# A change to a kernel

A Trainium2 kernel in raw Bass. Each change is traced through the code before it is run; then its result is given, and at the end why.

## The inputs

From the reference program:

~~~python
D_MODEL = 1024
BATCH = 1
SEQ = 512
DEPTH = 1
DEC_BATCH = 8
DEC_SEQ = 8
PAST_LEN = 4096
PAGE_SIZE = 128
M_HEADS = 4
M_DK = D_MODEL // 8
M_DV = D_MODEL // M_HEADS
G_HEADS = 4
G_DK = D_MODEL // 8
G_DV = D_MODEL // G_HEADS
G_RANK = 16
G_TAU = 16.0
D_FF = 2688
CONV_W = 3
PLE_DIM = 256
CHUNK = 64
EPS = 1e-6
MQK_W = M_HEADS * M_DK
MV_W = M_HEADS * M_DV
GK_W = G_HEADS * G_DK
GV_W = G_HEADS * G_DV
IN_SIZES = [MQK_W, MQK_W, MV_W, M_HEADS, M_HEADS, MV_W,
            GK_W, GK_W, GV_W, G_RANK, GV_W,
            D_MODEL, D_MODEL]
N_IN = sum(IN_SIZES)
SPLIT_IDX = [int(v) for v in np.cumsum(IN_SIZES)[:-1]]
kernel_name = "mlstm_gla_gated_hybrid_step"
_drawn_inputs = setup_inputs
def setup_inputs(seed: int = 0) -> dict:
    key = jax.random.key(seed)
    ks = iter(jax.random.split(key, 40))
    def nrm(shape, scale):
        return jax.random.normal(next(ks), shape, jnp.float32) * scale
    def gain(shape):
        return 1.0 + nrm(shape, 0.05)
    d = {}
    d['x_prompt'] = nrm((BATCH, SEQ, D_MODEL), 1.0)
    d['x_sample'] = nrm((DEC_BATCH, DEC_SEQ, D_MODEL), 1.0)
    d['state_mlstm_C'] = nrm((DEPTH, DEC_BATCH, M_HEADS, M_DK, M_DV), 0.05)
    d['state_mlstm_n'] = nrm((DEPTH, DEC_BATCH, M_HEADS, M_DK), 0.5)
    d['state_mlstm_m'] = nrm((DEPTH, DEC_BATCH, M_HEADS), 1.0)
    d['state_gla_S'] = nrm((DEPTH, DEC_BATCH, G_HEADS, G_DK, G_DV), 0.1)
    d['state_ffn_conv'] = nrm((DEPTH, DEC_BATCH, CONV_W - 1, D_FF), 1.0)
    d['p_prompt'] = nrm((DEPTH, BATCH, SEQ, PLE_DIM), 1.0)
    d['p_sample'] = nrm((DEPTH, DEC_BATCH, DEC_SEQ, PLE_DIM), 1.0)
    d['norm_mix_g'] = gain((DEPTH, D_MODEL))
    d['w_in'] = nrm((DEPTH, D_MODEL, N_IN), D_MODEL ** -0.5)
    d['b_mi'] = nrm((DEPTH, M_HEADS), 0.1)
    d['b_mf'] = jnp.linspace(3.0, 6.0, M_HEADS, dtype=jnp.float32)[None, :] + nrm((DEPTH, M_HEADS), 0.1)
    d['g_mnorm'] = gain((DEPTH, MV_W))
    d['w_lr2'] = nrm((DEPTH, G_RANK, GK_W), G_RANK ** -0.5)
    d['b_lr2'] = nrm((DEPTH, GK_W), 0.1)
    d['g_gnorm'] = gain((DEPTH, GV_W))
    d['w_pa'] = nrm((DEPTH, MV_W, D_MODEL), MV_W ** -0.5)
    d['w_pb'] = nrm((DEPTH, GV_W, D_MODEL), GV_W ** -0.5)
    d['w_o'] = nrm((DEPTH, D_MODEL, D_MODEL), 0.5 * D_MODEL ** -0.5)
    d['norm_ffn_g'] = gain((DEPTH, D_MODEL))
    d['w_up'] = nrm((DEPTH, D_MODEL, 2 * D_FF), D_MODEL ** -0.5)
    d['conv_w'] = nrm((DEPTH, CONV_W, D_FF), CONV_W ** -0.5)
    d['conv_b'] = nrm((DEPTH, D_FF), 0.02)
    d['w_down'] = nrm((DEPTH, D_FF, D_MODEL), 0.5 * D_FF ** -0.5)
    d['norm_ple_g'] = gain((DEPTH, D_MODEL))
    d['w_ple_gate'] = nrm((DEPTH, D_MODEL, D_MODEL), D_MODEL ** -0.5)
    d['w_ple_proj'] = nrm((DEPTH, PLE_DIM, D_MODEL), 0.5 * PLE_DIM ** -0.5)
    d['final_norm_g'] = gain((D_MODEL,))
    return d
def setup_inputs(seed=0):
    import zlib
    import numpy as np
    out = dict(_drawn_inputs(seed))
    spreads = {}
    factors = {'g_mnorm': 7.476, 'g_gnorm': 6.989, 'conv_b': 8.0, 'norm_ple_g': 133.857}
    for name, (base, spread) in spreads.items():
        noise = np.random.default_rng([zlib.crc32(name.encode()), seed]).standard_normal(out[name].shape)
        drawn = base * np.exp(spread * noise) if base else spread * noise
        out[name] = __import__('jax').numpy.asarray(drawn.astype(out[name].dtype))
    for name, factor in factors.items():
        out[name] = (out[name] * factor).astype(out[name].dtype)
    return out
~~~

## The kernel

This version passes the check below. Parts that the changes do not touch are left out, as marked.

~~~python
from contextlib import ExitStack
import numpy as np
import concourse.bass as bass
from concourse import mybir
F32 = mybir.dt.float32
F32R = mybir.dt.float32r
I8 = mybir.dt.int8
ALU = mybir.AluOpType
ACT = mybir.ActivationFunctionType
P = 128
D = 1024
KT = D // P
TP, NB, LS = 512, 8, 8
TS = NB * LS
T = TP + TS
HALF = T // 2
H = 4
DK, DV = 128, 256
L = 128
NC = TP // L
FF = 2688
FT = FF // P
PLE = 256
PK = PLE // P
RANK = 16
TAU = 16.0
EPS = 1e-6
NY_POOL = 3
NGT = 4
IDLE_PRODUCTS = 7
V_BY_VECTOR = {"mv": (1, 3), "gv": (0, 1, 3)}
UW = 2048
NORM_MIX, NORM_M, NORM_G, NORM_FFN, NORM_PLE, NORM_OUT = range(6)
PROMPT_LEVELS = [64, 32, 16, 8, 4, 2, 1]
SAMPLE_LEVELS = [4, 2, 1]
ZMO, ZGG, ZGA, ZGB = 0, 8, 16, 24
def chunk_span(c):
    return (c * L, L) if c < NC else (TP, TS)
def plan():
    units = [("misc", 0)]
    units += [("mq", i) for i in range(2)] + [("mk", i) for i in range(2)] + [("mv", i) for i in range(4)]
    units += [("gq", i) for i in range(2)] + [("gk", i) for i in range(2)] + [("gv", i) for i in range(4)]
    units += [(n, i) for n in ("mo", "gg", "ga", "gb") for i in range(4)]
    units += [(n, i) for n in ("pa", "pb", "wo") for i in range(4)]
# ... lines 45 to 48 left out
    def lo(u):
        if u >= 1 and u + 1 < len(units) and units[u + 1] != ("pgate", 4):
            sched.append(("lo", u + 1))
    def unit(kind, i, after=None, before=()):
        u = at[(kind, i)]
        sched.append(("unit", u))
        late = {"mv": 1, "gv": 1, "up": -1, "down": -1, "pproj": 4, "pgate": -1}.get(kind, 0)
        if late < 0:
            lo(u)
        sched.extend(before)
        for n in range(2 if kind == "pgate" else len(tiles_of(kind, i))):
            sched.append(("tile", u, n))
            sched.extend((after or {}).get(n, ()))
            if n == late:
                lo(u)
    def units_of(kind, n, after):
        for i in range(n):
            unit(kind, i, {0: after.get(2 * i, ()), 1: after.get(2 * i + 1, ())})
    unit("misc", 0)
    sched += [("rsum", 0), ("rspread", 0), ("misc_scale",)]
    units_of("mq", 2, {0: [("rows", 0)], 1: [("rows", 1)]})
    units_of("mk", 2, {0: [("rows", 2)], 2: [("rows", 3)]})
    for i in range(4):
        unit("mv", i, {2: [("m1", 0)]} if i == 3 else None)
    units_of("gq", 2, {n: [("m2", n), ("m1", n + 1), *([("tnorm", "m", n // 2)] if n % 2 else [])] for n in range(NC)})
    units_of("gk", 2, {0: [("hpre", "m", 0)], 1: [("hout", "m", 0), ("tnorm", "m", 2)],
                       2: [("hk", "m", 0, 0)], 3: [("hk", "m", 0, 1), ("la", 0)]})
    unit("gv", 0, {1: [("la_scan", 0)], 2: [("hk", "m", 0, 2)], 4: [("hk", "m", 0, 3), ("la", 1)]})
    unit("gv", 1, {0: [("sload", 1)], 2: [("la_scan", 1)], 3: [("hpre", "m", 1)], 4: [("hout", "m", 1), ("la", 2)]})
    unit("gv", 2, {0: [("hk", "m", 1, 0)], 2: [("hk", "m", 1, 1), ("la_scan", 2)],
                   4: [("hk", "m", 1, 2), ("la", 3)]})
    unit("gv", 3, {0: [("hk", "m", 1, 3)], 2: [("la_scan", 3)], 4: [("gpre", 0), ("lpre", 0, 0)]})
    for c in range(NC):
        units_of_gate = {
            0: [("gkt", c), ("lev", c, 0), ("lpre", c, 1)],
            1: [("lev", c, 1), ("lpre", c, 2), ("tnorm", *(("g", c - 1) if c else ("m", 3)))],
            2: [("lev", c, 2), ("lpre", c, 3)],
            3: [("lev", c, 3), ("gout", c), ("gpre", c + 1), ("lpre", c + 1, 0)],
        }
        kind, i = ("mo", 2 * c) if c < 2 else ("gg", 2 * c - 4)
        unit(kind, i, {n: units_of_gate[n] for n in range(2)})
        unit(kind, i + 1, {n: units_of_gate[2 + n] for n in range(2)})
    units_of("ga", 4, {0: [("gkt", NC), ("lev", NC, 0), ("lpre", NC, 1), ("sload", 2)],
                       1: [("lev", NC, 1), ("gload",), ("tnorm", "m", NC)],
                       2: [("bt", "m", 0), ("hpre", "g", 0)],
                       3: [("bt", "m", 1), ("hout", "g", 0)],
                       4: [("hk", "g", 0, 0)], 5: [("hk", "g", 0, 1), ("tnorm", "g", NC - 1)],
                       6: [("hk", "g", 0, 2)], 7: [("hk", "g", 0, 3)]})
    units_of("gb", 4, {0: [("bt", "m", 2), ("sload", 3), ("hpre", "g", 1)],
                       1: [("bt", "m", 3), ("hout", "g", 1)],
                       2: [("hk", "g", 1, 0)], 3: [("hk", "g", 1, 1), ("tnorm", "g", NC)],
                       4: [("hk", "g", 1, 2)], 5: [("hk", "g", 1, 3)],
                       6: [("bt", "m", 4), ("bt", "m", 5)], 7: [("bt", "m", 6), ("bt", "m", 7)]})
    units_of("pa", 4, {n: [("bt", "g", n)] for n in range(KT)})
    units_of("pb", 4, {})
    units_of("wo", 4, {})
    for i in range(FT):
        unit("up", i, before=(("rsum", 1), ("rspread", 1)) if i == 0 else ())
    for i in range(2 * KT):
        unit("down", i)
    unit("pproj", 0, {KT - 2: [("rsum", 2)]}, )
    out = {10: [("rsum", 3)], 12: [("rspread", 3), ("yout", 0), ("yout", 1)], 13: [("yout", 2)],
           15: [("yout", n) for n in range(3, 5)]}
    for i in range(4):
        unit("pgate", i, {n: out.get(2 * i + n, ()) for n in range(2)}, before=(("rspread", 2),) if i == 0 else ())
    for i in (2, 3):
        for n in (2, 3):
            g = 2 * i + n + 2
            sched.append(("tile", at[("pgate", i)], n))
            sched.extend(out.get(g, ()))
        if i == 2:
# ... lines 120 to 124 left out
MID = {("mq", 0, 0): {KT: ("rsum", 0)}, ("mq", 0, 1): {4: ("rspread", 0)},
       ("up", 0, 0): {KT - 1: ("rsum", 1)}, ("up", 0, 1): {4: ("rspread", 1)},
       ("pgate", 0, 0): {KT: ("rspread", 2)}}
SPANS = [(2 * L, T), (0, 2 * L)]
X_PIECES = [(0, 1), (1, 2), (2, 4), (4, 6), (6, 8)]
PLE_ORDER = [(0, n) for n in range(KT)] + [(1, (n + 4) % KT) for n in range(KT)]
def chunks_of(n):
    return {3: (2, 3, 4), 4: (0, 1)}.get(n, tuple(range(NC + 1)))
def levels_of(c, g):
    return (PROMPT_LEVELS if c < NC else SAMPLE_LEVELS)[2 * g:2 * g + 2]
# ... lines 135 to 165 left out
def build(nc, ins, outs):
# ... lines 167 to 184 left out
    zs = nc.dram_tensor("gate_scratch", [32, P, T], F32).ap()
    hs = nc.dram_tensor("residual_scratch", [KT, P, T], F32).ap()
    with ExitStack() as ctx:
        base = 16512
        where = [base]
        def at(name, shape, dt, offset):
            return nc.alloc_sbuf_tensor_at(name, shape, dt, offset=offset)
        def put(name, shape, dt=F32):
            n = int(np.prod(shape[1:])) * (1 if dt == I8 else 4)
            t = at(name, shape, dt, where[0])
            where[0] += (n + 31) // 32 * 32
            return t
        ident = put("ident", [P, P])
        ones = put("ones", [P, P])
# ... lines 199 to 211 left out
        CONVST = where[0]
# ... lines 213 to 217 left out
        X = where[0]
# ... lines 219 to 221 left out
        VM = X + 36864
        vm = at("vm", [P, NC + 1, H, DV + 1], F32, VM)
        xT = at("xT", fm, F32, VM)
        VG = VM + 20576
# ... lines 226 to 232 left out
        r32 = at("r32", [P, 2, T], F32, VG + 8224 + 4608)
        QM = VG + 20480
        mq = at("mq", [P, H, T], F32, QM)
        mk = at("mk", [P, H, T], F32, QM + 9216)
# ... lines 237 to 242 left out
        QG = QM + 18432
        gq = at("gq", [P, H, T], F32, QG)
        gk = at("gk", [P, H, T], F32, QG + 9216)
        rowt = [at(f"rowt{i}", [H, T], F32, QG + 2304 * i) for i in range(8)]
        ROW_LI, ROW_XF, ROW_LF, ROW_B, ROW_M, ROW_D0, ROW_D1, ROW_T = range(8)
        ST = QG + 18432
        st = [at(f"st{i}", [P, NB, DV + 1], F32, ST + 8224 * i) for i in range(2)]
# ... lines 250 to 257 left out
        QB = G0 + 8192
# ... lines 259 to 264 left out
        MK = QB + 6400 + 1056
# ... lines 266 to 269 left out
        SM = MK + 6912
# ... lines 271 to 294 left out
        FS = X + 36864 + 2 * FT * T * 4
        GW = 2 + TP + NB * (2 + LS)
# ... lines 297 to 316 left out
        ps = ctx.enter_context(nc.psum_tensor("ps", [P, 2, 2, 512], F32))
        aux = ctx.enter_context(nc.psum_tensor("aux", [P, 4, 512], F32))
        def sem(name):
            return ctx.enter_context(nc.semaphore(name))
        def sems(name, n):
            return [sem(f"{name}{i}") for i in range(n)]
        raw_in = sems("raw_in", 2)
# ... lines 324 to 328 left out
        aux_ready = sem("aux_ready")
# ... lines 330 to 334 left out
        gains_in = sem("gains_in")
        x_in = sems("x_in", len(X_PIECES))
        dve_step = sem("dve_step")
        act_step = sem("act_step")
# ... lines 339 to 355 left out
        r32_in = sem("r32_in")
        fm_ready = sem("fm_ready")
        v_ready = sem("v_ready")
        vlow_in = sem("vlow_in")
        p_pre = sem("p_pre")
        p_exp = sem("p_exp")
        qt_ready = sem("qt_ready")
        kt_ready = sem("kt_ready")
        at_ready = sem("at_ready")
        c_ready = sem("c_ready")
        s_ready = sem("s_ready")
        kv_go = sem("kv_go")
        kv_hi = sem("kv_hi")
        blk_ready = sem("blk_ready")
        st_in = sems("st_in", 2)
        st_n = sem("st_n")
        st_new = sem("st_new")
        st_out = sems("st_out", 2)
        cp_out = sem("cp_out")
        out_done = sem("out_done")
        h_out = sem("h_out")
        la_abs = sem("la_abs")
        la_ln = sem("la_ln")
        cum_ready = sem("cum_ready")
        g_go = sem("g_go")
        eb_ready = sem("eb_ready")
        kd_sub = sem("kd_sub")
        kd_exp = sem("kd_exp")
        kf_ready = sem("kf_ready")
        xl_sub = sem("xl_sub")
        xl_exp = sem("xl_exp")
        xl_ready = sem("xl_ready")
        stg_full = sem("stg_full")
        stg_out = sems("stg_out", 2)
        tn_pre = sem("tn_pre")
        tn_root = sem("tn_root")
        tn_done = sem("tn_done")
        gt_in = sems("gt_in", NGT)
        gt_sig = sem("gt_sig")
        gt_used = sem("gt_used")
# ... lines 396 to 401 left out
        mg_lo = sem("mg_lo")
        xr_in = sems("xr_in", 2)
        h_pre = sem("h_pre")
        c_hi = sem("c_hi")
        c_lo = sem("c_lo")
        hs_out = sems("hs_out", 2)
        ff_g = sem("ff_g")
        ff_cv = sem("ff_cv")
# ... lines 410 to 431 left out
        def two(ap):
            return ap.rearrange("p (a b) -> p a b", a=2)
        def tile(t):
            return ps[:, t % 2, :, 0:HALF]
        def bcast(ap, n, where_):
            shape = list(ap.shape)
            return ap.unsqueeze(where_).broadcast_to(shape[:where_] + [n] + shape[where_:])
        def f32(ap):
            return ap.bitcast(F32)
        def pair_no(which, p):
            return 2 * (which == "g") + p
        ST_LOADED = [16, 80, 96, 160]
        def hm_of(x, k):
            return x[k // 4][:, k % 4, :]
        def both_of(k):
            x, k0 = both[0 if k < 4 else 1 if k < 6 else 2]
            return x[:, k - k0, :]
        def half_of(e):
            return slice(TS * e, TS * (e + 1))
# ... lines 451 to 461 left out
        def xl_buffer(c, g, n):
            return (xl01[:, 0], xl01[:, 1], xl2[:, 0], xl3[:, 0])[2 * (g % 2) + n]
        @block.sync
        def _(sp):
            sp.dma_start(gains[:, :, :], ins["gains"]).then_inc(gains_in, 16)
            for u, (kind, i) in enumerate(units):
                s = u % 2
                if (kind, i) == ("ga", 0):
                    sp.wait_ge(tile_ready, tiles_until[units.index(("gv", 3))])
                    sp.dma_start(convst[:, :, :, :], ins["convst"]).then_inc(convst_in, 16)
                if (kind, i) == ("mv", 2):
                    sp.wait_ge(aux_ready, job_at[("rows", 3)] + 3)
                    for h in range(H):
                        for k, x in enumerate((r1, ri)):
                            sp.dma_start(r32[32 * h:32 * h + 1, k, :], x[h:h + 1, :]).then_inc(r32_in, 16)
                if u == 1:
                    sp.wait_ge(x_in[3], 16)
# ... lines 479 to 483 left out
                else:
                    src = {"pa": "w_pa", "pb": "w_pb", "wo": "w_o", "up": "w_up", "pproj": "w_pproj",
                           "pgate": "w_pgate", "down": "w_down"}.get(kind, "w_in")
                    if src == "w_in":
# ... lines 488 to 490 left out
                        if u == 1:
                            sp.dma_start(ident[:, :], ins["ident"]).then_inc(ident_in, 16)
                            for n, dst in (("cmask", cmaskf[:, :, :]), ("nmask", nmask[:, :, :]),
                                           ("sel", sel[:, :, :]), ("bmask", bmask[:, :]), ("convw", convw[:, :, :]),
                                           ("convb", convb[:, :]), ("blr", blr[:, :]), ("bgate", bgate[:, :]),
                                           ("m0", m0[:, :]), ("wlr", wlr[:, :]), ("nst", nst[:, :, :])):
                                sp.dma_start(dst, ins[n]).then_inc(const_in, 16)
                    elif kind == "down":
                        a, b = (0, 11 * P) if i % 2 == 0 else (11 * P, FF)
# ... lines 500 to 506 left out
        NCONST = 11 * 16
        def raw_count(u):
            return 16 * (u // 2 + 1)
        def width(u):
            kind, i = units[u]
            if kind == "misc":
                return KT * P
            if kind == "down":
                return 11 * P if i % 2 == 0 else 10 * P
            return UW
        def used(eng, u):
            kind, i = units[u]
            if kind == "down" and i % 2 == 0:
                eng.wait_ge(half_done, i // 2 + 1)
            else:
                eng.wait_ge(tile_ready, tiles_until[u])
        @block.gpsimd
        def _(pool):
            pool.wait_ge(rs_ready, 5)
            lo, hi = SPANS[1]
            for k, (_, n) in enumerate(PLE_ORDER[KT:KT + NY_POOL]):
                pool.wait_ge(y_pre, k + 1)
                nc.gpsimd.tensor_tensor(yt[:, n, lo:hi], yt[:, n, lo:hi], rsv[:, lo:hi], ALU.mult)\
                    .then_inc(yp_ready, 1)
        @block.tensor
        def _(pe):
            def bank(j):
                if use_of[j] > 1:
                    pe.wait_ge(aux_free[bank_of[j]], use_of[j] - 1)
                return aux[:, bank_of[j], :]
            def slot(t):
                if t >= 2:
                    pe.wait_ge(tile_free[t % 2], t // 2)
# ... lines 540 to 554 left out
            def rspread(n):
                pe.wait_ge(rs_diag, n + 1)
                j, d = job_at[("rspread", n)], vrs if n else sq[:, 1]
                if n >= 3:
# ... lines 559 to 567 left out
                    return
                nc.tensor.matmul(bank(j), ones[:, :], d[:, 0:TP], start=True, stop=True).then_inc(aux_ready, 1)
                nc.tensor.matmul(bank(j + 1)[:, 0:TS], ones[0:TS, :], d[0:TS, TP:], start=True, stop=True)\
                    .then_inc(aux_ready, 1)
            def rows_of(x):
                return lambda k: x[:, k, :]
            def mid_stage(s):
                (rsum if s[0] == "rsum" else rspread)(s[1])
            def product(t, blocks, hi, lo, s, start=True, stop=True, ready=None, mid={}, low_part=None):
                for n, (col, k) in enumerate(blocks):
                    if n in mid:
# ... lines 579 to 628 left out
            for s in sched:
# ... lines 630 to 640 left out
                elif s[0] == "tile":
# ... lines 642 to 682 left out
                    else:
# ... lines 684 to 693 left out
                        product(t, [(k * 2 * P + n * P, k) for k in range(KT)], hi, lo, w, ready=ready, mid=mid,
                                low_part=u + 1 if n == 0 and not ready else None)
                elif s[0] == "bt":
                    which, n = s[1], s[2]
# ... lines 698 to 700 left out
                    rows = half_of(hd % 2)
                    b = bank(j)
                    for c in range(NC):
                        mm = nc.tensor.transpose(b[:, c * L:(c + 1) * L], v[:, c, hd, c0:c0 + P], ident[:, :])
                    mm.then_inc(aux_ready, 1)
                    nc.tensor.transpose(bank(j + 1)[:, 0:TS], v[rows, NC, 2 + hd // 2, c0:c0 + P], ident[rows, rows])\
                        .then_inc(aux_ready, 1)
                elif s[0] == "rsum" and s[1] >= 2:
                    rsum(s[1])
                elif s[0] == "rspread" and s[1] >= 3:
                    rspread(s[1])
                elif s[0] == "rows" and s[1] == 3:
                    pe.wait_ge(row_exp, 4)
                    pe.wait_ge(const_in, NCONST)
                    b = bank(j)
                    for c in range(NC):
                        mm = nc.tensor.transpose(b[:, c * P:(c + 1) * P], rr[:, c * L:(c + 1) * L], ident[:, :])
                    mm.then_inc(aux_ready, 1)
                    b = bank(j + 1)
                    nc.tensor.transpose(b[0:TS, 0:P], rr[:, TP:T], ident[:, :]).then_inc(aux_ready, 1)
                    b = bank(j + 2)
                    n = NC + NB
                    for h in range(H):
                        mm = nc.tensor.matmul(b[:, h * n:(h + 1) * n], sel[:, h, :], rowc[:, 4, :],
                                              start=True, stop=True)
                    mm.then_inc(aux_ready, 1)
                elif s[0] == "m1":
                    c = s[1]
                    t0, ln = chunk_span(c)
                    if c == 0:
                        pe.wait_ge(r32_in, 8 * 16)
                        pe.wait_ge(fm_ready, 2 * H)
                    banks = [bank(j + h) for h in range(H)]
                    for k in range(2):
                        for h in range(H):
                            r = slice(32 * h, 32 * h + 1)
                            nc.tensor.matmul(banks[h][:, k * P:k * P + ln], ones[r, :], r32[r, k, t0:t0 + ln],
                                             start=True, stop=True)
                    for h in range(H):
                        nc.tensor.transpose(banks[h][0:ln, 2 * P:3 * P], mk[:, h, t0:t0 + ln], ident[:, :])
                    for h in range(H):
                        nc.tensor.matmul(banks[h][0:ln, 3 * P:3 * P + ln], mk[:, h, t0:t0 + ln],
                                         mq[:, h, t0:t0 + ln], start=True, stop=True).then_inc(aux_ready, 1)
                elif s[0] == "m2":
                    c = s[1]
                    if c == 0:
                        pe.wait_ge(v_ready, H * (NC + 1))
                    pe.wait_ge(kt_ready, c + 1)
                    for h in range(H):
                        b = bank(j + h)
                        nc.tensor.matmul(b[:, 0:DV + 1], ktok[:, h, :], vm[:, c, h, :], start=True, stop=True)\
                            .then_inc(aux_ready, 1)
                    pe.wait_ge(at_ready, c + 1)
                    pe.wait_ge(qt_ready, c + 1)
                    for h in range(H):
                        b = bank(j + H + h)
                        mm = nc.tensor.matmul(b[:, 0:DV + 1], att[:, h, :], vm[:, c, h, :],
                                              start=True, stop=c == 0)
                        if c:
                            pe.wait_ge(c_ready, H * (c - 1) + h + 1)
                            mm = nc.tensor.matmul(b[:, 0:DV + 1], qt[:, h, :], cst[:, c % 2, h, :],
                                                  start=False, stop=True)
                        mm.then_inc(aux_ready, 1)
                elif s[0] == "hout":
                    which, p = s[1], s[2]
                    q = pair_no(which, p)
# ... lines 767 to 773 left out
                    else:
                        pe.wait_ge(v_ready, 2 * H * (NC + 1))
                    out = bank(j)
                    for e in range(2):
                        r = half_of(e)
                        nc.tensor.matmul(out[r, 0:wd], att[r, p, 0:TS], v[r, NC, p, 0:wd], start=True, stop=False)
                    for i in range(4):
                        for e in range(2):
# ... lines 782 to 803 left out
                elif s[0] == "gkt":
                    c = s[1]
                    t0, ln = chunk_span(c)
                    if c == 0:
                        pe.wait_ge(fm_ready, 4 * H)
                    b = bank(j)
                    for h in range(H):
# ... lines 811 to 853 left out
        def _(dve):
            V = nc.vector
            n_step = [0]
            def link(ins):
                n_step[0] += 1
                ins.then_inc(dve_step, 1)
                dve.wait_ge(dve_step, n_step[0])
            def job(j):
                dve.wait_ge(aux_ready, j + 1)
                return aux[:, bank_of[j], :]
            def free(ins, j):
                ins.then_inc(aux_free[bank_of[j]], 1)
# ... lines 866 to 876 left out
            def lo_part(u):
                s, n = u % 2, width(u)
                dve.wait_ge(split_hi, u + 1)
                V.tensor_tensor(wlo[:, s, 0:n], wraw[:, s, 0:n], f32(whi[:, s, 0:n]), ALU.subtract)\
                    .then_inc(split_lo, 1)
# ... lines 882 to 905 left out
            def rspread(n, j):
# ... lines 907 to 918 left out
                dve.sem_inc(rs_ready, 1)
            def split_lo_of(dst, src, hi, done):
                V.tensor_tensor(dst, src, f32(hi), ALU.subtract).then_inc(done, 1)
            def add_square(n, x):
                if n == 0:
                    link(V.tensor_tensor(acc[:, :], x, x, ALU.mult))
                else:
                    link(V.tensor_tensor(sq2[:, :], x, x, ALU.mult))
                    i = V.tensor_tensor(acc[:, :], acc[:, :], sq2[:, :], ALU.add)
                    if n == KT - 1:
                        i.then_inc(sq_sum, 1)
                    else:
                        link(i)
# ... lines 932 to 1048 left out
            def merge_ple(g):
                n, (lo, hi) = PLE_ORDER[g][1], SPANS[g // KT]
                x = sgp[:, g % 2, 0:hi - lo]
                if g == 0:
                    dve.wait_ge(pj_ready, KT // 2)
                dve.wait_ge(pg_sig, g + 1)
                link(V.tensor_tensor(x, x, pj[:, n, lo:hi], ALU.mult))
                V.tensor_tensor(h3[:, n, lo:hi], x, h2[:, n, lo:hi], ALU.add).then_inc(h3_new, 1)
# ... lines 1057 to 1069 left out
            def yout(n):
                lo, hi = SPANS[0]
                V.scalar_tensor_tensor(yt[:, n, lo:hi], h3[:, n, lo:hi], gains[:, NORM_OUT, n:n + 1],
                                       rsv[:, lo:hi], ALU.mult, ALU.mult).then_inc(y_ready, 1)
            def gt_take():
                k = ng["gt"]
                ng["gt"] += 1
                dve.wait_ge(gt_sig, k + 1)
                return k
            def tnorm(which, c):
# ... lines 1080 to 1083 left out
                S = [nsm[:, k, 0:hn] for k in range(6)]
# ... lines 1085 to 1117 left out
            for s in sched:
# ... lines 1119 to 1140 left out
                elif s[0] == "tile":
# ... lines 1142 to 1153 left out
                    elif i[1] in V_BY_VECTOR[kind]:
                        h, c = i
                        if kind == "gv" and h == 0:
                            dve.wait_ge(cp_out, 16)
                            dve.wait_ge(aux_ready, job_at[("m1", NC)] + 4)
                        dve.wait_ge(tile_ready, t + 1)
                        dst = vm[:, c, h, 0:DV] if kind == "mv" else vg[:, c, h, :]
# ... lines 1161 to 1188 left out
                elif s[0] == "rows" and s[1] == 0:
                    dve.wait_ge(const_in, NCONST)
                    R = [x[:, :] for x in rowt]
# ... lines 1192 to 1207 left out
                elif s[0] == "rows" and s[1] == 2:
# ... lines 1209 to 1220 left out
                    link(V.tensor_tensor(rowc[:, 4, :], rowc[:, 2, :], rowc[:, 1, :], ALU.add))
                    def spread(dst, row, k):
                        for lo, hi, n, w, c0 in ((0, TP, NC, L, 0), (TP, T, NB, LS, NC)):
                            V.tensor_tensor(dst[:, lo:hi].rearrange("p (c s) -> p c s", s=w),
                                            row[:, lo:hi].rearrange("p (c s) -> p c s", s=w),
                                            bcast(rowc[:, k, c0:c0 + n], w, 2), ALU.add)
# ... lines 1227 to 1379 left out
                        def late(x):
                            return x.rearrange("p h (b s) -> p h b s", s=2 * w)[:, :, :, w:]
                        if c < NC:
                            i = V.copy_predicated(late(att[:, :, :]), late(bcast(cmask[:, k, :], H, 1)),
                                                  b[:, 0:H * L // 2].rearrange("p (h b s) -> p h b s", h=H, s=w))
                        else:
                            for e in range(2):
                                r = half_of(e)
                                i = V.copy_predicated(late(att[r, 0:2, 0:TS]), late(bcast(cmask[r, k, r], 2, 1)),
                                                      b[r, 0:TS].rearrange("p (h b s) -> p h b s", h=2, s=w))
                        free(i, j + n)
                        dve.wait_ge(aux_free[bank_of[j + n]], use_of[j + n])
                    if g == (3 if c < NC else 1):
                        dve.sem_inc(at_ready, 1)
                elif s[0] == "gout":
                    c = s[1]
                    if c == 0:
                        dve.wait_ge(st_out[1], 16 * 8)
                    for h in range(H):
                        b = job(j + h)
                        new = gst[:, (c + 1) % 2, h, :]
                        if c == 0:
                            i = V.tensor_copy(new, b[:, 0:DV])
                        else:
                            i = V.scalar_tensor_tensor(new, gst[:, c % 2, h, :], pw[:, h, L - 1:L], b[:, 0:DV],
                                                       ALU.mult, ALU.add)
                        free(i, j + h)
                        dve.wait_ge(aux_free[bank_of[j + h]], use_of[j + h])
                        dve.sem_inc(s_ready, 1)
                elif s[0] == "hpre":
                    which, p = s[1], s[2]
                    q = pair_no(which, p)
                    dve.wait_ge(aux_ready, j)
# ... lines 1413 to 1418 left out
                    if q == 0:
                        V.tensor_scalar(v2[:, :, DV + 1], ones[:, 0:2], 0.0, None, ALU.mult)
                    dve.wait_ge(kv_hi, q + 1)
                    dve.wait_ge(v_ready, (1 + (which == "g")) * H * (NC + 1))
# ... lines 1423 to 1427 left out
                    for e in range(2):
                        dve.wait_ge(st_in[e], ST_LOADED[q])
                        if which == "m":
                            V.tensor_copy(st[e][:, :, DV], nst[:, 2 * p + e, :]).then_inc(st_n, 1)
                    if which == "m":
                        dve.wait_ge(st_n, 2 * (p + 1))
                elif s[0] == "hout":
                    continue
                elif s[0] == "hk":
                    which, p, i = s[1:]
                    wd = DV + 1 if which == "m" else DV
                    for e in range(2):
                        h = 2 * p + e
                        for g in range(2):
                            n, r = 4 * g + i, 2 * e + g
                            b, x = job(j + r), st[e][:, n, 0:wd]
                            k = carry[:, h, NC + n:NC + n + 1] if which == "m" else \
                                pw[:, h, (n + 1) * LS - 1:(n + 1) * LS]
                            free(V.scalar_tensor_tensor(x, x, k, b[:, 0:wd], ALU.mult, ALU.add), j + r)
                    for r in range(4):
                        dve.wait_ge(aux_free[bank_of[j + r]], use_of[j + r])
                    if which == "m" and i == 3:
                        for e in range(2):
                            n = V.tensor_copy(nout[:, 2 * p + e, 0:NB], st[e][:, :, DV])
                        link(n)
                    dve.sem_inc(st_new, 1)
                elif s[0] == "tnorm":
                    tnorm(s[1], s[2])
                elif s[0] == "bt":
                    which, n = s[1], s[2]
                    b = job(j)
                    if which == "m" and n == KT // 2:
                        for k in range(2):
                            dve.wait_ge(st_out[k], 16 * 16)
                    g = gt_take()
                    if which == "g":
                        V.tensor_tensor(gt[:, g % NGT, :], gt[:, g % NGT, :], sgt[:, :], ALU.mult).then_inc(silu_used, 1)
                        dve.wait_ge(silu_used, n + 1)
                    k = gains[:, NORM_M if which == "m" else NORM_G, n:n + 1]
                    free(V.scalar_tensor_tensor(bt_t[:, 0, 0:TP], b, k, gt[:, g % NGT, 0:TP], ALU.mult, ALU.mult), j)
                    free(V.scalar_tensor_tensor(bt_t[:, 0, TP:], job(j + 1)[:, 0:TS], k, gt[:, g % NGT, TP:],
                                                ALU.mult, ALU.mult), j + 1)
                    for a in range(2):
                        dve.wait_ge(aux_free[bank_of[j + a]], use_of[j + a])
                    dve.sem_inc(gt_used, 1)
                    dve.sem_inc(bt_pre, 1)
                    m = n + (KT if which == "g" else 0)
                    dve.wait_ge(bt_hi, m + 1)
                    split_lo_of(hm_of(hmlo, n) if which == "m" else alo[:, n, :], bt_t[:, 0, :],
# ... lines 1477 to 1479 left out
        def _(act):
            A = nc.scalar
            n_step = [0]
            def link(ins):
                n_step[0] += 1
                ins.then_inc(act_step, 1)
                act.wait_ge(act_step, n_step[0])
            def hi_part(u):
                s, n = u % 2, width(u)
                act.wait_ge(raw_in[s], raw_count(u))
                if u >= 2:
                    used(act, u - 2)
                A.activation(whi[:, s, 0:n], wraw[:, s, 0:n], ACT.Copy).then_inc(split_hi, 1)
            def root(src, dst, done):
                A.activation(dst, src, ACT.Sqrt).then_inc(done, 1)
            gate_use = []
            for s in sched:
                if s[0] == "bt":
                    gate_use.append(((ZMO if s[1] == "m" else ZGG) + s[2], s[1] == "g"))
                elif s[0] == "tile" and units[s[1]][0] in ("pa", "pb"):
                    kind, i = tiles_of(*units[s[1]])[s[2]]
                    gate_use.append(((ZGA if kind == "pa" else ZGB) + i, False))
            ng = {"gt": 0, "gl": 0, "stg": 0, "tn": 0, "lv": 0}
            def gate_load():
                k = ng["gl"]
                if k >= len(gate_use):
                    return
                ng["gl"] += 1
                if k >= NGT:
                    act.wait_ge(gt_used, k - NGT + 1)
                z = gate_use[k][0]
                act.wait_ge(stg_out[z % 2], 16 * (z // 2 + 1))
                act.dma_start(gt[:, k % NGT, :], zs[z, :, :]).then_inc(gt_in[k % NGT], 16)
            def gate_sigmoid():
                k = ng["gt"]
                ng["gt"] += 1
                act.wait_ge(gt_in[k % NGT], 16 * (k // NGT + 1))
                silu = gate_use[k][1]
                if silu:
                    m = sum(x[1] for x in gate_use[:k])
                    if m:
                        act.wait_ge(silu_used, m)
                A.activation(sgt[:, :] if silu else gt[:, k % NGT, :], gt[:, k % NGT, :], ACT.Sigmoid).then_inc(gt_sig, 1)
            def square(g):
                n, (lo, hi) = PLE_ORDER[g][1], SPANS[g // KT]
                act.wait_ge(h3_new, g + 1)
                if g >= 2:
                    m = g - 2
                    if m % KT == KT - 1:
                        act.wait_ge(sq_sum, 4)
                    else:
                        act.wait_ge(sq_used, m - m // KT + 1)
                A.activation(sqp[g % 2][:, lo:hi], h3[:, n, lo:hi], ACT.Square).then_inc(h3_sq, 1)
                if 0 <= g - KT < NY_POOL:
                    A.activation(yt[:, n, lo:hi], h3[:, n, lo:hi], ACT.Copy,
                                 scale=gains[:, NORM_OUT, n:n + 1]).then_inc(y_pre, 1)
            def state_load(q):
                if q == 2:
                    act.wait_ge(st_out[0], 16 * 8)
                    act.wait_ge(cp_out, 32)
                src = ins["C_in"] if q < 2 else ins["S_in"]
                for e in range(2):
                    act.dma_start(st[e][:, :, 0:DV], src[2 * (q % 2) + e, :, :, :]).then_inc(st_in[e], 16)
            def state_reload(q, i):
                src = ins["C_in"] if q < 2 else ins["S_in"]
                for e in range(2):
                    act.wait_ge(st_out[e], 16 * (4 * (q - 1) + i + 1))
                    act.dma_start(st[e][:, i:NB:4, 0:DV], src[2 * (q % 2) + e, :, i:NB:4, :]).then_inc(st_in[e], 16)
            def copy_out(j, dst, src_p, wd):
                act.wait_ge(aux_ready, j + 1)
                i = A.activation(dst, aux[0:src_p, bank_of[j], 0:wd], ACT.Copy)
                i.then_inc(aux_free[bank_of[j]], 1)
                act.wait_ge(aux_free[bank_of[j]], use_of[j])
                act.sem_inc(h_out, 1)
            for n, (k0, k1) in enumerate(X_PIECES):
                act.dma_start(xT[:, k0:k1, :], ins["xT"][:, k0:k1, :]).then_inc(x_in[n], 16)
            act.wait_ge(init_done, 1)
            A.activation(stat[:, 0, :], stat[:, 1, :], ACT.Sqrt).then_inc(act_warm, 1)
            act.wait_ge(act_warm, 1)
            act.wait_ge(gains_in, 16)
            for s in sched:
                j, t = job_at[s], tile_at.get(s)
                if s[0] == "norm_in":
# ... lines 1563 to 1569 left out
                    for k in range(KT):
# ... lines 1571 to 1573 left out
                        if k == 3:
                            hi_part(1)
                elif s[0] == "unit":
                    u = s[1]
                    if u >= 1 and u + 1 < len(units) and units[u + 1] != ("pgate", 4):
                        hi_part(u + 1)
                elif s[0] == "split":
                    hi_part(s[1])
                elif s[0] == "tile":
                    kind, i = tiles_of(*units[s[1]])[s[2]]
                    tt = t
                    if kind in ("mv", "gv"):
# ... lines 1586 to 1595 left out
                        if kind == "gv" and h == 0 and c == 2:
                            act.wait_ge(cp_out, 16)
                            act.wait_ge(aux_ready, job_at[("m1", NC)] + 4)
                        if kind == "mv" and h == 1 and c == 0:
                            state_load(0)
                        act.wait_ge(tile_ready, tt + 1)
                        if c == NC:
                            if h:
                                act.wait_ge(v_ready, (kind == "gv") * H * (NC + 1) + h * (NC + 1))
                            A.activation(vlow[kind][:, :], ps[TS:, tt % 2, 0, 0:DV], ACT.Copy,
                                         scale=rscol[TS:, NC:NC + 1]).then_inc(vlow_in, 1)
# ... lines 1607 to 1693 left out
                elif s == ("rows", 2):
# ... lines 1695 to 1700 left out
                    act.dma_start(outs["m"], mout[:, :]).then_inc(out_done, 16)
                elif s[0] == "m1":
                    c = s[1]
                    t0, ln = chunk_span(c)
                    act.wait_ge(p_pre, c + 1)
                    A.activation(pw[0:ln, :, 0:ln], pw[0:ln, :, 0:ln], ACT.Exp).then_inc(p_exp, 1)
                elif s[0] == "m2":
                    c = s[1]
                    for h in range(H):
                        copy_out(j + H + h, vm[:, c, h, :], P, DV + 1)
                    if c == NC - 1:
                        act.wait_ge(c_ready, NC * H + 1)
                        act.dma_start(outs["C_p"], cst[:, 0, :, 0:DV]).then_inc(cp_out, 16)
                elif s[0] == "hpre":
                    which, p = s[1], s[2]
                    wd = DV + 1 if which == "m" else DV
                    act.wait_ge(kv_go, pair_no(which, p) + 1)
                    A.activation(kh[:, :], ktok[:, p, :], ACT.Copy)
                    A.activation(v2[:, 0, 0:wd], (vm if which == "m" else vg)[:, NC, p, 0:wd], ACT.Copy)\
                        .then_inc(kv_hi, 1)
                elif s[0] == "hout":
                    which, p = s[1], s[2]
                    copy_out(j, (vm if which == "m" else vg)[:, NC, 2 + p, :], P, DV + 1 if which == "m" else DV)
                elif s[0] == "hk":
                    which, p, i = s[1:]
                    q = pair_no(which, p)
                    if p == 0 and i:
                        state_reload(q + 1, i - 1)
                    act.wait_ge(st_new, 4 * q + i + 1)
                    dst = outs["C_s"] if which == "m" else outs["S_s"]
                    for e in range(2):
                        act.dma_start(dst[2 * p + e, :, i:NB:4, :], st[e][:, i:NB:4, 0:DV]).then_inc(st_out[e], 16)
                    if which == "m" and p == 1 and i == 3:
                        act.dma_start(outs["n"], nout[:, :, :]).then_inc(out_done, 16)
                elif s[0] == "sload":
                    if s[1] == 2:
                        state_load(2)
                    else:
                        state_reload(s[1], 3)
                elif s[0] == "la":
                    act.wait_ge(la_abs, s[1] + 1)
                    x = stg[:, s[1] % 2, :]
                    link(A.activation(x, x, ACT.Exp, scale=-1.0))
                    A.activation(x, x, ACT.Ln, bias=1.0).then_inc(la_ln, 1)
                elif s[0] == "gpre":
                    c = s[1]
                    t0, ln = chunk_span(c)
                    act.wait_ge(g_go, c + 1)
                    act.wait_ge(kd_sub, c + 1)
                    A.activation(kf[:, :, 0:ln], kf[:, :, 0:ln], ACT.Exp, scale=1 / TAU).then_inc(kd_exp, 1)
                    A.activation(pw[:, :, 0:ln], cum[:, :, t0:t0 + ln], ACT.Exp, scale=1 / TAU).then_inc(eb_ready, 1)
                elif s[0] == "lpre":
                    c, g = s[1:]
                    ln = chunk_span(c)[1]
# ... lines 1755 to 1760 left out
                elif s[0] == "gout":
# ... lines 1762 to 1764 left out
                    if c == NC - 1:
                        act.wait_ge(s_ready, NC * H)
                        act.dma_start(outs["S_p"], gst[:, 0, :, :]).then_inc(cp_out, 16)
                elif s[0] == "tnorm":
                    ng["tn"] += 1
                    act.wait_ge(tn_pre, ng["tn"])
                    hn = H if s[2] < NC else 2
                    root(nsm[:, 2, 0:hn], nsm[:, 3, 0:hn], tn_root)
                elif s[0] == "gload":
                    act.wait_ge(at_ready, 2 * (NC + 1))
                    for _ in range(NGT):
                        gate_load()
                elif s[0] == "bt":
                    m = s[2] + (KT if s[1] == "g" else 0)
                    gate_sigmoid()
                    act.wait_ge(bt_pre, m + 1)
                    A.activation(hm_of(hmhi, s[2]) if s[1] == "m" else ahi[:, s[2], :], bt_t[:, 0, :], ACT.Copy)\
                        .then_inc(bt_hi, 1)
                    gate_load()
            act.wait_ge(out_done, 48)
            act.wait_ge(y_out, 16 * 2 * KT)
            for k in range(2):
                act.wait_ge(st_out[k], 16 * 16)
            act.wait_ge(cp_out, 32)
def pack(w, width):
    k, n = w.shape
    v = w.reshape(k // P, P, n // width, width).transpose(2, 1, 0, 3)
    return np.ascontiguousarray(v).reshape(n // width, P, k // P * width)
def vec(g):
    return np.ascontiguousarray(g.reshape(-1, P).T)
def constants():
    i = np.arange(P)
    s, t = i[:, None], i[None, :]
    cmask = np.zeros((P, 8, P), np.float32)
    for n, w in enumerate(PROMPT_LEVELS):
        cmask[:, n, :] = (s // (2 * w) == t // (2 * w)) & (s // w % 2 == 0) & (t // w % 2 == 1)
    cmask[:, 7, :] = s == t
    nmask = np.full((P, 2, P), -1e30, np.float32)
# ... lines 1803 to 1807 left out
    bmask = (i[:, None] % 32 // LS == np.arange(4)[None, :]).astype(np.float32)
    return {"ident": np.eye(P, dtype=np.float32), "cmask": cmask, "nmask": nmask, "sel": sel, "bmask": bmask}
def kernel(x_prompt, x_sample, state_mlstm_C, state_mlstm_n, state_mlstm_m, state_gla_S,
           state_ffn_conv, p_prompt, p_sample, norm_mix_g, w_in, b_mi, b_mf, g_mnorm, w_lr2,
# ... lines 1812 to 1816 left out
    def tokens(p, s):
        x = np.concatenate([a(p).reshape(TP, -1), a(s).reshape(TS, -1)], axis=0)
        return np.ascontiguousarray(x.T.reshape(-1, P, T).transpose(1, 0, 2))
# ... lines 1820 to 1850 left out
    ins = {n: nc.dram_tensor(f"in_{n}", x.shape, mybir.dt.from_np(x.dtype), kind="ExternalInput").ap()
# ... lines 1852 to 1854 left out
    outs = {n: nc.dram_tensor(f"out_{n}", s, F32, kind="ExternalOutput").ap() for n, s in shapes.items()}
# ... lines 1856 to 1869 left out
~~~

## The check

Each version is built for the chip and then run in the instruction-level simulator with its race detector on. The run must end, and the outputs must be finite and agree with the reference within bounds. A version can fail by a data race, a semaphore race, a deadlock, NaN or inf, wrong values, a read of memory that it has not written, or a refusal by the build. The simulator fills memory that was never written with NaN and refuses most reads of bytes that still belong to an earlier tile. The race detector takes semaphore waits and drains, with what follows from them, as order. Queue order serves between TensorE's matmuls and transposes, except in the row-tile case below; on another engine it does not order a compute instruction's write after an earlier compute instruction's read, whatever the distance. It also counts as data races, when nothing orders them, two engines on one PSUM bank and 32-partition quadrant, reads included; two matmuls from different row tiles of one tiling mode into one bank and quadrant; and two Pool instructions in which different Q7 cores both read or both write the same 16 partitions, the cores being counted from each operand's start partition. A wait on an engine's compute instruction covers its earlier compute instructions. Most reads of SBUF or PSUM bytes last written under another tensor's name are refused, padding included.

## Change 1, to the kernel above

~~~diff
--- before.py
+++ after.py
@@ -70,14 +70,13 @@
     units_of("mk", 2, {0: [("rows", 2)], 2: [("rows", 3)]})
     for i in range(4):
         unit("mv", i, {2: [("m1", 0)]} if i == 3 else None)
-    units_of("gq", 2, {n: [("m2", n), ("m1", n + 1), *([("tnorm", "m", n // 2)] if n % 2 else [])] for n in range(NC)})
-    units_of("gk", 2, {0: [("hpre", "m", 0)], 1: [("hout", "m", 0), ("tnorm", "m", 2)],
-                       2: [("hk", "m", 0, 0)], 3: [("hk", "m", 0, 1), ("la", 0)]})
-    unit("gv", 0, {1: [("la_scan", 0)], 2: [("hk", "m", 0, 2)], 4: [("hk", "m", 0, 3), ("la", 1)]})
-    unit("gv", 1, {0: [("sload", 1)], 2: [("la_scan", 1)], 3: [("hpre", "m", 1)], 4: [("hout", "m", 1), ("la", 2)]})
-    unit("gv", 2, {0: [("hk", "m", 1, 0)], 2: [("hk", "m", 1, 1), ("la_scan", 2)],
-                   4: [("hk", "m", 1, 2), ("la", 3)]})
-    unit("gv", 3, {0: [("hk", "m", 1, 3)], 2: [("la_scan", 3)], 4: [("gpre", 0), ("lpre", 0, 0)]})
+    units_of("gq", 2, {n: [("m2", n), *([("tnorm", "m", n // 2)] if n % 2 else []), ("m1", n + 1)] for n in range(NC)})
+    units_of("gk", 2, {0: [("hpre", "m", 0), ("la", 0)], 1: [("hout", "m", 0), ("la", 1)],
+                       2: [("hk", "m", 0, 0), ("la_scan", 0)], 3: [("hk", "m", 0, 1), ("la_scan", 1)]})
+    unit("gv", 0, {0: [("hk", "m", 0, 2)], 2: [("la", 2)], 3: [("hk", "m", 0, 3)], 4: [("la_scan", 2)]})
+    unit("gv", 1, {0: [("sload", 1)], 1: [("tnorm", "m", 2)], 2: [("la", 3)], 3: [("hpre", "m", 1)]})
+    unit("gv", 2, {0: [("hout", "m", 1)], 1: [("la_scan", 3)], 2: [("hk", "m", 1, 0)], 4: [("hk", "m", 1, 1)]})
+    unit("gv", 3, {0: [("hk", "m", 1, 2)], 2: [("hk", "m", 1, 3)], 4: [("gpre", 0), ("lpre", 0, 0)]})
     for c in range(NC):
         units_of_gate = {
             0: [("gkt", c), ("lev", c, 0), ("lpre", c, 1)],
@@ -728,19 +727,22 @@
                     c = s[1]
                     t0, ln = chunk_span(c)
                     if c == 0:
+                        pe.wait_ge(fm_ready, 2 * H)
+                    banks = []
+                    for h in range(H):
+                        banks.append(bank(j + h))
+                        nc.tensor.transpose(banks[h][0:ln, 2 * P:3 * P], mk[:, h, t0:t0 + ln], ident[:, :])
+                        nc.tensor.matmul(banks[h][0:ln, 3 * P:3 * P + ln], mk[:, h, t0:t0 + ln],
+                                         mq[:, h, t0:t0 + ln], start=True, stop=True)
+                    if c == 0:
                         pe.wait_ge(r32_in, 8 * 16)
-                        pe.wait_ge(fm_ready, 2 * H)
-                    banks = [bank(j + h) for h in range(H)]
                     for k in range(2):
                         for h in range(H):
                             r = slice(32 * h, 32 * h + 1)
-                            nc.tensor.matmul(banks[h][:, k * P:k * P + ln], ones[r, :], r32[r, k, t0:t0 + ln],
-                                             start=True, stop=True)
-                    for h in range(H):
-                        nc.tensor.transpose(banks[h][0:ln, 2 * P:3 * P], mk[:, h, t0:t0 + ln], ident[:, :])
-                    for h in range(H):
-                        nc.tensor.matmul(banks[h][0:ln, 3 * P:3 * P + ln], mk[:, h, t0:t0 + ln],
-                                         mq[:, h, t0:t0 + ln], start=True, stop=True).then_inc(aux_ready, 1)
+                            mm = nc.tensor.matmul(banks[h][:, k * P:k * P + ln], ones[r, :], r32[r, k, t0:t0 + ln],
+                                                  start=True, stop=True)
+                            if k == 1:
+                                mm.then_inc(aux_ready, 1)
                 elif s[0] == "m2":
                     c = s[1]
                     if c == 0:
@@ -1724,12 +1726,12 @@
                 elif s[0] == "hk":
                     which, p, i = s[1:]
                     q = pair_no(which, p)
-                    if p == 0 and i:
-                        state_reload(q + 1, i - 1)
                     act.wait_ge(st_new, 4 * q + i + 1)
                     dst = outs["C_s"] if which == "m" else outs["S_s"]
                     for e in range(2):
                         act.dma_start(dst[2 * p + e, :, i:NB:4, :], st[e][:, i:NB:4, 0:DV]).then_inc(st_out[e], 16)
+                    if p == 0 and i:
+                        state_reload(q + 1, i - 1)
                     if which == "m" and p == 1 and i == 3:
                         act.dma_start(outs["n"], nout[:, :, :]).then_inc(out_done, 16)
                 elif s[0] == "sload":
~~~

### Trace

1. The hunks, in order.
 - Schedule, gq: `("tnorm","m",n//2)` moves ahead of `("m1",n+1)`.
 - Schedule, gk and gv: `la` 0 and 1 move to gk tiles 0 and 1, and `la_scan` 0 and 1 to gk tiles 2 and 3. `tnorm m 2` goes to gv 1, `hout m 1` to gv 2, and the `hk` stages shift. This touches `stg`, `cum`, the aux banks, `vm` and `nsm`.
 - PE `m1`: transposes of `mk` and mk-mq products now come first. The rank-1 `ones`/`r32` products come last and carry the four `aux_ready` increments. Four aux banks are touched.
 - ACT `hk`: `state_reload(q + 1, i - 1)` moves from before the store of group i to after it. This touches `st[e]`, `st_out[e]` and `st_in[e]`.

2. Schedule, gq. For n=1 the order is m2(1), tnorm m 0, m1(2). For n=3 it is m2(3), tnorm m 1, m1(4). Could this form a cycle? ACT `tnorm` waits `tn_pre`, and DVE raises that in the same stage of the common `sched`. ACT's `m2` copies need PE's `m2`, which needs `at_ready` and `qt_ready` at c+1. Those come from m1(c), which stands earlier in the list. PE has no printed `tnorm` branch and may run ahead. No cycle appears in the printed lines; the body of tnorm is partly left out.

3. Schedule, `la`. ACT uses `stg[:, s[1] % 2, :]`. The new order is la 0, la 1, la_scan 0, la_scan 1, la 2, la_scan 2, la 3, la_scan 3. Is slot 0 refilled too early? la 2 comes after la_scan 0, and la 3 (slot 1) after la_scan 1, so each slot's reader precedes its refill in `sched`. `la_abs` and `la_ln` are still raised in the order 0, 1, 2, 3. The DVE code of these stages and the address of `cum` are left out, so no finding rests on them.

4. Schedule, states. hk m 0 0 and hk m 0 1 are at gk, hk m 0 2 and hk m 0 3 at gv 0, then `sload 1`, hpre m 1, hout m 1, and hk m 1 0..3. `tnorm m 2` still follows tnorm m 1. `state_reload(1,3)` in `sload` follows the store of hk m 0 3. hpre m 1 waits `st_in[e]` >= 80, which is one load of 16 plus four reloads of 16. All of these are issued earlier on ACT, so the counts agree.

5. PE `m1`, operands and readiness. `fm_ready` 2*H is waited before `mk` and `mq` are read, and `r32_in` 128 before `r32`. `ident` was already used by PE in `rows 3`. Banks: `bank(j+h)` waits `aux_free` before its own transpose, and each rank-1 product reuses a bank already taken.

6. PE `m1`, PSUM. Per bank, the columns are transpose 256..383, product 384..511, and rank-1 at 0.. and 128... The column ranges are disjoint and every matmul has start=True and stop=True. By the Trainium skill's PSUM page, `first_mm` clears bits and not data, so the earlier columns survive. Do row tiles collide? Row tile 32h writes only bank h, so no bank receives two different 32-row tiles within a job. The transpose and product use all 128 rows, a different tiling mode, and stand in queue order.

7. PE `m1`, increments. The k=1 products signal for h = 0, 1, 2, 3, giving j+1..j+4. A wait on such an instruction covers PE's earlier ones, hence also the transposes and mk-mq products. The gv guard `aux_ready >= job_at[("m1", NC)] + 4` now ends on the last reader of `r32`, so it still protects the overlaid bytes. This hunk holds.

8. ACT `hk`, first trips, q=0 and e=0. For i=0, wait `st_new` 1, then store 0 is issued; at completion `st_out[0]` = 16. For i=1, the new order is wait `st_new` 2, issue store 1, then `state_reload(1, 0)`. The reload waits `st_out[0] >= 16*(4*0+0+1)` = 16. Has anything waited for store 0 before store 1 goes out? `st_new` is raised by DVE after its scalar_tensor_tensor on groups 1 and 5, and DVE's `hk` waits only aux jobs and `aux_free`. The printed lines give no dependence on `st_out`.

9. Stores 0 and 1 can therefore both be in flight on `st_out[0]`, with 32 increments possible, while the wait wants 16. Any mixture such as 8 from each meets it. The Trainium skill's DMA page describes exactly this: two DMAs in flight on one semaphore let "sem >= 16" pass before the first has landed, and one issuing queue gives no completion order. In the old order the reload's wait for 16 stood before store 1's issue, so only store 0 could supply the 16.

10. Consequence: `state_reload(1,0)` writes `st[e][:, 0:NB:4, 0:DV]`, the bytes that store 0 may still be reading.

11. Middle and last trips. At i=2, store 2 is issued, then the wait is for 32 while 48 are possible. At i=3 the wait is for 48 while 64 are possible. `sload 1` waits 64, the total issued, which is sound. The same pattern recurs for which = "g": q=2 gives waits of 16*9, 16*10 and 16*11, each with a further store outstanding. Stores of p=1 have no partial wait; `state_load(2)` and DVE `gout` use 128, the whole total. Hence six stages are exposed, each for both e.

12. Weighing. The `m1` rewrite closes through the moved increments, and the schedule moves show no printed fault. The first `hk m 0 1` stage puts two stores on one semaphore ahead of a wait for only the first one's count, in every schedule. The ambiguous wait is met before the reload, so a semaphore race ranks above a data race. Forecast: the detector reports a semaphore race on `st_out`.

Verdict before the run: it fails with a semaphore race (chance of passing: 5 in 100).

### Result

The version failed with a semaphore race.

~~~text
SemaphoreRace: Activation (I-13441) waits for semaphore $160 st_out0 >= 16, which can be met by Activation (I-13435) (incremented it to 16) and also by Activation (I-13438) (incremented it to 32): on hardware the wait may pass after either.
~~~

## Trying a fix

Steps 8 to 10 found it: I-13435 is store 0, I-13438 store 1, and I-13441 the wait for `st_out0` >= 16 in `state_reload(1, 0)`. The reload must stand before the next store again; step 11's p=0 stages share these lines.

~~~diff
--- before.py
+++ after.py
@@ -1727,10 +1727,10 @@
                     which, p, i = s[1:]
                     q = pair_no(which, p)
+                    if p == 0 and i:
+                        state_reload(q + 1, i - 1)
                     act.wait_ge(st_new, 4 * q + i + 1)
                     dst = outs["C_s"] if which == "m" else outs["S_s"]
                     for e in range(2):
                         act.dma_start(dst[2 * p + e, :, i:NB:4, :], st[e][:, i:NB:4, 0:DV]).then_inc(st_out[e], 16)
-                    if p == 0 and i:
-                        state_reload(q + 1, i - 1)
                     if which == "m" and p == 1 and i == 3:
                         act.dma_start(outs["n"], nout[:, :, :]).then_inc(out_done, 16)
~~~

Each partial wait now sees exactly as many stores issued as it counts: 4q+i of them for 16*(4q+i), and the next store is issued after the wait. The `st_in` totals stay 80 and 160, and no cycle arises, since the reload waits only for issued stores. The schedule moves and the `m1` rewrite remain. The risk is a second fault in the left-out `la`, `la_scan` or `tnorm` code, likely small because each slot keeps its order. Chance of passing: 84 in 100.

The patched version passed the check.

The run confirms that the semaphore race is gone and that no second fault shows in the simulator; the patched version was not run on a chip. It cures the fault by taking back the whole `hk` hunk, so the store of group i no longer goes out ahead of the reload of group i-1. "must stand before the next store" is too strong: separate semaphores for the stores in flight would also do. The `m1` and schedule hunks passed together, so neither is proven alone.

## Why change 1 failed

The deciding rule is on the Trainium skill's DMA page: two DMAs in flight on one semaphore let a partial count pass before the first has landed. An increment that the wait did not count is safe when it is ordered after the wait, or after the increments that the wait counted. Here store 1 had neither order. Before the change, the reload's wait stood ahead of the next store's issue on the same engine and gave that order.

A chip could be harmed where the store and the reload put the same bytes on different DMA engines. Both are issued from `act`, and within one ring the reload's write comes after the store's read, but nothing orders them across engines. There the reload may overwrite bytes of `st[e]` that an earlier store still reads, spoiling `C_s` or `S_s` (not run).

The trace in hindsight. The forecast was right. Steps 8 and 9 decided it. The later waits of 32 and 48, the sound total of 64 in `sload 1`, and 16*9 to 16*11 for q=2 all agree with the code.

Step 10 names the overwrite of `st[e]`. On the chip it is unordered only across DMA engines, which the step does not say. It follows from the same wait and no run shows it separately; in the patched version the wait covers exactly the stores issued so far, which removes it too. The pass also supports steps 2 to 7 in the simulator, since the schedule and the `m1` rewrite remain. Steps 2 and 3 leaned on partly unseen `tnorm` and `la` code and said so.

To carry over. When a DMA is moved ahead of a wait on the semaphore it also increments, compare the waited count with the total then issued on that semaphore. If the count is smaller, the DMA must be ordered after the wait or after the increments that the wait counts; otherwise wait for the total or give the transfers in flight separate semaphores.
